# A change to a kernel

A Trainium2 kernel in raw Bass. Each change is traced through the code before it is run; then its result is given, and at the end why.

## The inputs

From the reference program:

~~~python
D_MODEL = 1024
BATCH = 1
SEQ = 512
DEPTH = 1
DEC_BATCH = 1
DEC_SEQ = 256
PAST_LEN = 128
SSM_EXPAND = 2
D_INNER = SSM_EXPAND * D_MODEL
SSM_HEAD_DIM = 64
SSM_HEADS = D_INNER // SSM_HEAD_DIM
SSM_GROUPS = 8
HEADS_PER_GROUP = SSM_HEADS // SSM_GROUPS
D_STATE = 128
CONV_K = 5
CHUNK = 128
CONV_CH = D_INNER + 2 * SSM_GROUPS * D_STATE
DT_MIN = 1e-3
DT_MAX = 1e-1
POOL_WIDTH = D_MODEL
POOL_WINDOWS = (2, 4, 8, 16)
POOL_GROUPS = len(POOL_WINDOWS)
POOL_GROUP_DIM = POOL_WIDTH // POOL_GROUPS
N_EXPERTS = 16
CAPACITY_FACTOR = 2
EXPERT_FF = 2816
EPS = 1e-6
IN_COLS = D_INNER + CONV_CH + 2 * SSM_HEADS + POOL_WIDTH + 2 * D_MODEL
kernel_name = "hybrid_ssd_pool_ec_encoder"
~~~

The reference program's inputs, by name, type and shape:

~~~text
x_prompt: float32 [1, 512, 1024]
x_sample: float32 [1, 256, 1024]
norm_mix_w: float32 [1, 1024]
w_in: float32 [1, 1024, 9280]
conv_w: float32 [1, 5, 4096]
conv_b: float32 [1, 4096]
dt_bias_f: float32 [1, 32]
dt_bias_b: float32 [1, 32]
a_log_f: float32 [1, 32]
a_log_b: float32 [1, 32]
d_skip: float32 [1, 32]
ssm_norm_w: float32 [1, 2048]
w_ssm_out: float32 [1, 2048, 1024]
w_pool: float32 [1, 4, 256, 256]
pool_scale: float32 [1, 1024]
w_o: float32 [1, 1024, 1024]
norm_ffn_w: float32 [1, 1024]
w_router: float32 [1, 1024, 16]
w_gate: float32 [1, 16, 1024, 2816]
w_up: float32 [1, 16, 1024, 2816]
w_down: float32 [1, 16, 2816, 1024]
norm_final_w: float32 [1024]
~~~

## The kernel

This version passes the check below. Parts that the changes do not touch are left out, as marked.

~~~python
from contextlib import ExitStack
import concourse.bass as bass
from concourse import mybir
F32 = mybir.dt.float32
F32R = mybir.dt.float32r
I32 = mybir.dt.int32
ALU = mybir.AluOpType
ACT = mybir.ActivationFunctionType
AX_X = mybir.AxisListType.X
P = 128
D = 1024
KD = D // P
SEQS = (512, 256)
T = sum(SEQS)
NT = T // P
NTP = SEQS[0] // P
G = 8
H = 4
HD = 64
GW = H * HD
NH = 2 * G * H
# ... lines 22 to 27 stand in the diff
POOL_IN = PB + SEQS[0] + 2 * PB + SEQS[1] + PB
E = 16
CAPS = tuple(2 * s // E for s in SEQS)
SLOTS = sum(CAPS)
FT = 2816 // P
UNITS = (2,) * 5 + (1,) + (2,) * 5 + (1,)
NU = len(UNITS)
RAW = 3
UT = max(UNITS)
UW = UT * P * (2 * KD + KD)
# ... lines 38 to 43 stand in the diff
BWD_STATE = {2: 0, 1: 1, 0: 2, 4: 3}
def chunk_col(c):
    return c * P + (4 if c >= NTP else 0)
def heads(ap):
    return ap.rearrange("p (h w) -> p h w", h=H)
def per_head(ap):
    return ap.unsqueeze(2).to_broadcast([P, H, HD])
class Steps:
    def __init__(self, eng, sem, base=0):
        self.eng, self.sem, self.base, self.n = eng, sem, base, 0
    def __call__(self, ins):
        ins.then_inc(self.sem, 1)
        self.n += 1
        self.eng.wait_ge(self.sem, self.base + self.n)
class Alloc:
    def __init__(self, nc, ctx):
        self.nc, self.ctx = nc, ctx
    def sb(self, name, shape, dt=F32):
        return self.ctx.enter_context(self.nc.sbuf_tensor(name, shape, dt))
    def ps(self, name, shape):
        return self.ctx.enter_context(self.nc.psum_tensor(name, shape, F32))
    def sem(self, name):
        return self.ctx.enter_context(self.nc.semaphore(name))
    def sems(self, *names):
        return [self.sem(n) for n in names]
def prepare(nc, A, cst, hT, head_tab, acs):
    with ExitStack() as ctx:
        a = Alloc(nc, ctx)
        ident, tri_f, tri_b, ones, neg_half = cst
# ... lines 73 to 80 left out
        bias = a.sb("bias", [P, NH])
# ... lines 82 to 93 left out
        m_x, m_xT, m_small, m_const, m_acs = a.sems("m_x", "m_xT", "m_small", "m_const", "m_acs")
        s_ssq, s_rstd, s_diag, s_bc, s_hT = a.sems("s_ssq", "s_rstd", "s_diag", "s_bc", "s_hT")
        s_dt, s_dve, s_act, s_cum, s_cumT, s_copy = a.sems("s_dt", "s_dve", "s_act", "s_cum", "s_cumT", "s_copy")
        s_neg, s_absv, s_ones, s_dA, s_de = a.sems("s_neg", "s_absv", "s_ones", "s_dA", "s_de")
# ... lines 98 to 124 left out
        def _(act):
# ... lines 126 to 139 left out
            act.activation(e[:], e[:], ACT.Exp).then_inc(s_act, 1)
            for d, src in enumerate((p_bc, p_T)):
                act.wait_ge(s_cumT, d + 1)
                act.activation(acT[:, d].rearrange("r c l -> r (c l)"), src[0:G * H, 0:T], ACT.Copy).then_inc(s_copy, 1)
            act.wait_ge(s_de, 1)
            act.activation(v[:], v[:], ACT.Exp).then_inc(s_act, 1)
            act.activation(z[:], acum[:], ACT.Exp).then_inc(s_act, 1)
            act.activation(q[:], tot[:], ACT.Exp).then_inc(s_act, 1)
        @block.tensor
        def _(pe):
# ... lines 150 to 153 left out
            mm.then_inc(s_bc, 1)
            pe.wait_ge(s_hT, KD)
            pe.wait_ge(m_small, 16)
            for c in range(NT):
                for k in range(KD):
                    mm = pe.matmul(cum(p_dt)[:, c, :], hT[:, k, c * P:(c + 1) * P], wdt[:, k, :],
                                   start=(k == 0), stop=(k == KD - 1))
            mm.then_inc(s_dt, 1)
            pe.wait_ge(s_dA, 3)
            for c in range(NT):
                for t, w in ((p_f, tri_f), (p_b, tri_b), (p_tot, ones)):
                    mm = pe.matmul(cum(t)[:, c, :], w[:], dA[:, c, :], start=True, stop=True)
            mm.then_inc(s_cum, 1)
            for d, (t, w) in enumerate(((p_bc, tri_f), (p_T, tri_b))):
                for c in range(NT):
                    mm = pe.matmul(t[0:G * H, c * P:(c + 1) * P], dAd[:, d, c, :], w[:],
                                   start=True, stop=True)
                mm.then_inc(s_cumT, 1)
        @block.vector
        def _(dve):
            dve.wait_ge(m_const, 96)
            dve.wait_ge(s_rstd, 2)
            for c in range(NT):
                ins = dve.tensor_scalar(diag[:, c, :], ident[:], rstd[:, c:c + 1], None, ALU.mult)
            ins.then_inc(s_diag, 1)
            dve.wait_ge(m_xT, 16)
            dve.wait_ge(s_bc, 1)
            for k in range(KD):
                dve.scalar_tensor_tensor(out=hT[:, k, :], in0=xT[:, k, :], scalar=nmix[:, k:k + 1],
                                         in1=p_bc[:, 0:T], op0=ALU.mult, op1=ALU.mult).then_inc(s_hT, 1)
# ... lines 184 to 211 left out
            dve.tensor_tensor(v[:], tot[:], acum[:], ALU.subtract).then_inc(s_de, 1)
            dve.tensor_copy(head_tab[:, :, ACUM], by_group(acum[:]))
# ... lines 214 to 218 left out
            dve.tensor_copy(head_tab[:, :, DC], by_group(q[:]))
def mixer(nc, A, cst, hT, head_tab, acs, ys):
    with ExitStack() as ctx:
# ... lines 222 to 234 stand in the diff
        xtok = a.sb("xtok", [P, NT, GW])
        btok = a.sb("btok", [P, NT, P])
        cbm = a.sb("cbm", [P, NT, 2, P])
        xdt = a.sb("xdt", [P, NT, 2, GW])
# ... lines 239 to 246 stand in the diff
        sqj = a.sb("sqj", [P, GW])
        ssq = a.sb("ssqg", [P, NT])
        rstd = a.sb("rstdg", [P, NT])
        yt = a.sb("yt", [P, 2, T])
        pp = [a.ps(f"pp{i}", [P, 1024]) for i in range(2)]
# ... lines 252 to 263 stand in the diff
        s_tr, s_xb, s_cbm, s_ct, s_xdt = a.sems("s_tr", "s_xb", "s_cbm", "s_ct", "s_xdt")
        s_ust, s_stm, s_st = a.sems("s_ust", "s_stm", "s_st")
        s_seg, s_exp, s_m, s_y = a.sems("s_seg", "s_exp", "s_m", "s_y")
        s_ycs, s_yc, s_yz = a.sems("s_ycs", "s_yc", "s_yz")
        s_sq, s_rs, s_yn, s_yt, s_yte = a.sems("s_sq", "s_rs", "s_yn", "s_yt", "s_yte")
        def is0(g):
            return isinstance(g, int) and g == 0
        block = ctx.enter_context(nc.Block())
# ... lines 272 to 278 stand in the diff
            with sp.Fori(1, G) as g:
                for j in range(4):
                    sp.wait_ge(s_proj, 6 * g + (j - 5))
                    sp.dma_start(wx[:, j], A["w_x"][g, j]).then_inc(s_wx[j], 16)
                sp.wait_ge(s_proj, 6 * g)
                sp.dma_start(wz[:], A["w_z"][g]).then_inc(s_wz, 16)
# ... lines 285 to 298 stand in the diff
                pool.sem_inc(s_go, 1)
                for lo, hi in ((0, NTP), (NTP, NT)):
                    col = chunk_col(lo)
                    ins = pool.tensor_copy(ct[:, lo:hi, :].rearrange("p c n -> p (c n)"),
                                           u[:, 3, col:col + (hi - lo) * P])
                ins.then_inc(s_ct, 1)
# ... lines 305 to 320 stand in the diff
                rs = Steps(pool, s_rs, 2 * gs)
                rs(pool.tensor_scalar(ssq[:], ssq[:], 1.0 / GW, EPS, ALU.mult, ALU.add))
                rs(pool.tensor_tensor(rstd[:], ssq[:], neg_half[:], ALU.pow))
            pool.memset(pad[:], 0.0).then_inc(s_zero, 1)
            ssd(0)
            with pool.Fori(1, G) as gs:
                ssd(gs)
        @block.scalar
# ... lines 329 to 338 stand in the diff
                    act.wait_ge(s_u, 4 * g + (j - 1))
                act.activation(th[:, j % 2, :], u[:, j, :], ACT.Tanh).then_inc(s_tanh, 1)
            def tanh_z(g, j):
# ... lines 342 to 361 stand in the diff
                    act.wait_ge(s_rs, 2 * gs)
# ... lines 363 to 472 stand in the diff
                    pe.matmul(poff[:, 0, :], ct[:, c, :], st[:, FWD_STATE[c], 0, :], start=True, stop=True)
                if c in BWD_STATE:
                    pe.matmul(poff[:, 1, :], ct[:, c, :], st[:, BWD_STATE[c], 1, :], start=True, stop=True)
# ... lines 476 to 520 stand in the diff
                if j == 0 and not is0(g):
                    dve.wait_ge(s_tr, 6 * g)
                    dve.wait_ge(s_ct, g)
# ... lines 524 to 533 stand in the diff
                        tap(ins)
                ins.then_inc(s_conv, 1)
            def silu(g, j):
                dve.wait_ge(s_tanh, 4 * g + (j + 1))
                dve.wait_ge(s_conv, 4 * g + (j + 1))
                dve.scalar_tensor_tensor(out=u[:, j, :], in0=th[:, j % 2, :], scalar=1.0, in1=u[:, j, :],
                                         op0=ALU.add, op1=ALU.mult).then_inc(s_u, 1)
            def gate(g, j):
                lo, hi = (0, NTP) if j == 4 else (NTP, NT)
                dve.wait_ge(s_zt, 2 * g + (j - 3))
                flat = zs[:, lo:hi, :].rearrange("p c w -> p (c w)")
                dve.scalar_tensor_tensor(out=flat, in0=flat, scalar=1.0, in1=pp[j % 2][:, 0:(hi - lo) * GW],
                                         op0=ALU.add, op1=ALU.mult).then_inc(s_zs, 1)
            def conv_params(g):
                if not is0(g):
                    dve.wait_ge(s_conv, 4 * g)
                dve.tensor_scalar(conv_par[:].unsqueeze(1), conv_tab[:, bass.ds(g, 1), :], 0.5, None, ALU.mult)\
                   .then_inc(s_cpar, 1)
                dve.wait_ge(s_cpar, g + 1)
# ... lines 553 to 601 stand in the diff
                dve.wait_ge(s_xdt, 6 * gs + (c + 1))
                dirs = [d for d, have in enumerate((FWD_STATE, BWD_STATE)) if c in have]
                for d in dirs:
                    ins = dve.tensor_tensor(heads(off[:, d, :]), heads(poff[:, d, :]),
# ... lines 606 to 612 stand in the diff
                dve.wait_ge(s_yc, 6 * gs + (c + 1))
                dve.wait_ge(s_zs, 2 * gs + 2)
                dve.scalar_tensor_tensor(out=y[:, c, :], in0=y[:, c, :], scalar=0.5, in1=zs[:, c, :],
                                         op0=ALU.mult, op1=ALU.mult).then_inc(s_yz, 1)
            def normed(gs):
                dve.wait_ge(s_rs, 2 * gs + 2)
                dve.wait_ge(s_yz, 6 * gs + NT)
                for c in range(NT):
# ... lines 621 to 670 stand in the diff
            for j in range(4):
                conv(0, j)
                silu(0, j)
            gate(0, 4)
            gate(0, 5)
            both(1, 0)
            with dve.Fori(2, G) as g:
                both(g, g - 1)
            both(None, G - 1)
def merge(nc, A, hT, ys, mT):
    with ExitStack() as ctx:
        a = Alloc(nc, ctx)
        yT = a.sb("yT", [P, G, 2, T])
        wg = a.sb("wg", [P, 6, KD, P])
# ... lines 685 to 690 stand in the diff
        pooled = a.sb("pooled", [P, 2, T])
        ya = a.sb("ya", [P, 2, T])
        ta = a.sb("ta", [P, 2, T])
# ... lines 694 to 700 stand in the diff
        s_mm, s_ev, s_zero, s_win, s_pool, s_half, s_out, s_mg = a.sems(
            "q_mm", "q_ev", "q_zero", "q_win", "q_pool", "q_half", "q_out", "q_mg")
        U, YA, GA, MX, GB = range(5)
        steps = sum(len(WINDOWS[:q + 1]) for q in range(NQ))
        block = ctx.enter_context(nc.Block())
# ... lines 706 to 711 stand in the diff
                        order = (U, GA, GB)[j // 2]
                        sp.wait_ge(s_mm, 10 * (q - 1) + 2 * order + j % 2 + 1)
                    sp.dma_start(wg[:, j], A["w_g"][q, j]).then_inc(s_wg[j], 16)
                    if j == 1:
# ... lines 716 to 719 left out
                        if q == 0:
                            sp.dma_start(yT[:], ys.rearrange("g p i t -> p g i t")).then_inc(m_y, 16)
# ... lines 722 to 726 left out
                        sp.dma_start(icnt[:], A["icnt"][q].partition_broadcast(P)).then_inc(m_ic, 16)
        @block.tensor
        def _(pe):
            n = 0
            def product(lhs, rhs, count):
# ... lines 732 to 734 left out
                for n0, n1 in ((0, SEQS[0]), (SEQS[0], T)):
                    for k in range(count):
                        mm = pe.matmul(pq[n % 4][:, n0:n1], lhs(k), rhs(k)[:, n0:n1],
                                       start=(k == 0), stop=(k == count - 1))
                mm.then_inc(s_mm, 1)
                n += 1
            for q in range(NQ):
# ... lines 742 to 748 stand in the diff
                for i in range(2):
                    pe.wait_ge(s_wg[2 + i], 16 * (q + 1))
                    product(lambda k: wg[:, 2 + i, k, :], lambda k: hT[:, k, :], KD)
# ... lines 752 to 759 left out
        def _(act):
# ... lines 761 to 763 left out
            for q in range(NQ):
                for kind in range(5):
# ... lines 766 to 769 left out
                    for i in range(2):
                        act.wait_ge(s_mm, n + 1)
                        src = pq[n % 4]
                        if kind == U:
                            act.activation(up[:, i, PB:PB + SEQS[0]], src[:, 0:SEQS[0]], ACT.Copy)
                            ins = act.activation(up[:, i, 3 * PB + SEQS[0]:3 * PB + T], src[:, SEQS[0]:T], ACT.Copy)
                        elif kind == YA:
                            ins = act.activation(ya[:, i, :], src[:, 0:T], ACT.Copy)
                        elif kind == MX:
                            ins = act.activation(mx[:, i, :], src[:, 0:T], ACT.Copy,
                                                 scale=pscale[:, 2 * q + i:2 * q + i + 1])
                        else:
                            dst = ta if kind == GA else tb
                            ins = act.activation(dst[:, i, :], src[:, 0:T], ACT.Tanh, scale=0.5)
                        ins.then_inc(s_ev, 1)
                        n += 1
        @block.gpsimd
        def _(pool):
            pool.memset(up[:], 0.0).then_inc(s_zero, 1)
            done = 0
            for q in range(NQ):
# ... lines 791 to 794 left out
                for s in range(q + 1):
# ... lines 796 to 800 left out
                    pool.tensor_tensor(dst[:, :, 0:length], src[:, :, 0:length], src[:, :, shift:shift + length],
                                       ALU.add).then_inc(s_win, 1)
                    done += 1
                    src = dst
        @block.vector
# ... lines 806 to 811 stand in the diff
                dve.wait_ge(s_win, done)
                dve.wait_ge(s_ev, 10 * q + 2)
                dve.wait_ge(m_ic, 16 * (q + 1))
# ... lines 815 to 817 left out
                parts = ((0, SEQS[0], PB), (SEQS[0], T, 3 * PB))
                for lo, hi, border in parts:
                    n = hi - lo
                    ins = dve.tensor_tensor(pooled[:, :, lo:hi], src[:, :, lo + border - half:lo + border - half + n],
                                            icnt[:, lo:hi].unsqueeze(1).to_broadcast([P, 2, n]), ALU.mult)
                ins.then_inc(s_out, 1)
                chained += 1
                dve.wait_ge(s_out, chained)
                for lo, hi, border in parts:
                    ins = dve.tensor_tensor(pooled[:, :, lo:hi], pooled[:, :, lo:hi],
                                            up[:, :, lo + border:hi + border], ALU.subtract)
                ins.then_inc(s_pool, 1)
                dve.wait_ge(s_ev, 10 * q + 2 * GA + 2)
                ins = dve.scalar_tensor_tensor(out=ya[:], in0=ta[:], scalar=1.0, in1=ya[:], op0=ALU.add, op1=ALU.mult)
                ins.then_inc(s_out, 1)
                dve.wait_ge(s_ev, 10 * q + 2 * GB + 2)
                ins = dve.scalar_tensor_tensor(out=mx[:], in0=tb[:], scalar=1.0, in1=mx[:], op0=ALU.add, op1=ALU.mult)
                ins.then_inc(s_out, 1)
                chained += 2
                dve.wait_ge(s_out, chained)
                dve.scalar_tensor_tensor(out=mT[:, 2 * q:2 * q + 2, :], in0=ya[:], scalar=0.5, in1=mx[:],
                                         op0=ALU.mult, op1=ALU.add).then_inc(s_mg, 1)
def router(nc, A, cst, mT, h2, xa, idx, aff):
    with ExitStack() as ctx:
        a = Alloc(nc, ctx)
        ident, tri_f, tri_b, ones, neg_half = cst
# ... lines 844 to 856 left out
        ROWS = 32 + E
# ... lines 858 to 873 left out
        m_c, s_st, r_wo = a.sems("m_c", "r_st", "r_wo")
        s_x = a.sems("r_x0", "r_x1")
        s_xa = a.sems("r_xa0", "r_xa1")
        s_h2 = a.sems("r_h20", "r_h21")
        s_o, s_x2, s_sq, s_rs, s_h, s_t, s_ht, s_l, s_pr, s_mx, s_e = a.sems(
            "r_o", "r_x2", "r_sq", "r_rs", "r_h", "r_t", "r_ht", "r_l", "r_pr", "r_mx", "r_e")
        s_c, s_pb, s_pt, s_ch, s_pos, s_posT, s_oh, s_ia, s_init = a.sems(
# ... lines 881 to 1054 left out
        ident = cst[0]
# ... lines 1056 to 1086 left out
        turned = p_x[:].rearrange("p (k s) -> p k s", k=KD)[:, :, 0:SLOTS]
# ... lines 1088 to 1223 left out
            def turn(e, u):
                n = NU * e + u
                pe.wait_ge(s_hid, n + 3)
                pe.wait_ge(s_hl, n + 1)
                for i in range(UNITS[u]):
                    mm = pe.transpose(p_h[u % 2][:, i * SLOTS:(i + 1) * SLOTS], hid[:, u % 2, i * P:(i + 1) * P],
                                      ident[0:SLOTS, 0:SLOTS])
                mm.then_inc(s_t, 1)
# ... lines 1232 to 1314 left out
    ys = nc.dram_tensor("ys", (G, P, 2, T), F32).ap()
# ... lines 1316 to 1319 left out
        cst = [a.sb(n, [P, P]) for n in ("ident", "tri_f", "tri_b", "ones")] + [a.sb("neg_half", [P, NT])]
# ... lines 1321 to 1324 left out
            hT = m.sb("hT", [P, KD, T])
# ... lines 1326 to 1334 left out
def kernel(**inputs):
# ... lines 1336 to 1359 left out
    nw = w["ssm_norm_w"][0].reshape(G, 2, P).transpose(2, 0, 1)
    skip = np.broadcast_to(w["d_skip"][0].reshape(1, G, H), (P, G, H))
    gate = w["w_gate"][0].reshape(E, KD, P, FT, P)
# ... lines 1363 to 1376 left out
    for win in WINDOWS:
        for s in SEQS:
            pos = np.arange(s)
            n = np.clip(pos + win - win // 2, 0, s) - np.clip(pos - win // 2, 0, s)
            counts.append(1.0 / n)
    arrays = {
        "x": x.reshape(NT, P, D),
        "xT": x.T.reshape(KD, P, T).transpose(1, 0, 2),
        "norm_mix": w["norm_mix_w"][0].reshape(KD, P).T,
        "w_dt": dtw.transpose(0, 1, 3, 2, 4).reshape(P, KD, NH),
        "dt_bias": by_head(w["dt_bias_f"][0], w["dt_bias_b"][0]),
        "a_log": by_head(w["a_log_f"][0], w["a_log_b"][0]),
# ... lines 1389 to 1395 stand in the diff
        "pool_scale": w["pool_scale"][0].reshape(KD, P).T,
        "w_o": w["w_o"][0].reshape(KD, P, D).transpose(1, 0, 2),
        "norm_ffn": w["norm_ffn_w"][0],
        "w_router": w["w_router"][0].reshape(KD, P, E).transpose(1, 0, 2),
        "w_e": w_e,
        "norm_final": w["norm_final_w"],
        "ident": np.eye(P, dtype=np.float32),
        "tri_f": tri.T,
# ... lines 1404 to 1410 left out
    A = {k[3:]: nc.dram_tensor(k, v.shape, _mybir.dt.from_np(v.dtype), kind="ExternalInput").ap()
         for k, v in arrays.items()}
# ... lines 1413 to 1416 left out
~~~

## The check

Each version is built for the chip and then run in the instruction-level simulator with its race detector on. The run must end, and the outputs must be finite and agree with the reference within bounds. A version can fail by a data race, a semaphore race, a deadlock, NaN or inf, wrong values, a read of memory that it has not written, or a refusal by the build. The simulator fills memory that was never written with NaN and refuses most reads of bytes that still belong to an earlier tile.

## Change 1, to the kernel above

~~~diff
--- before.py
+++ after.py
@@ -22,6 +22,7 @@
 TAPS = 5
 CONV_IN = 2 + SEQS[0] + 4 + SEQS[1] + 2
 CONV_OUT = CONV_IN - (TAPS - 1)
+PARTS = 4 * 3 + NT
 NQ = 4
 WINDOWS = (2, 4, 8, 16)
 PB = 8
@@ -38,6 +39,7 @@
 EPS = 1e-6
 ACUM, DT, DTDE, DS, DC = range(5)
 LOG_TERMS = 9
+DEC = 3
 STATE_STEPS = ((0, 3), (1, 2), (2, 1), (4, 5))
 STATE_FROM = (None, 0, 1, None)
 FWD_STATE = {1: 0, 2: 1, 3: 2, 5: 3}
@@ -222,13 +224,13 @@
         a = Alloc(nc, ctx)
         ident, tri_f, tri_b, ones, neg_half = cst
         conv_tab = a.sb("conv_tab", [P, G, 4 * (TAPS + 1)])
-        out_tab = a.sb("out_tab", [P, G, 2 + H])
+        skip_tab = a.sb("skip_tab", [P, G, H])
         conv_par = a.sb("conv_par", [P, 4 * (TAPS + 1)])
-        out_par = a.sb("out_par", [P, 2 + H])
+        skip = a.sb("skip", [P, H])
         head_par = a.sb("head_par", [P, 5, NT, 2 * H])
         wx = a.sb("wx", [P, 4, KD, P])
         wz = a.sb("wz", [P, KD, GW])
-        pad = a.sb("pad", [P, 4, CONV_IN])
+        pad = a.sb("pad", [P, 2, CONV_IN])
         u = a.sb("u", [P, 4, CONV_OUT])
         th = a.sb("th", [P, 2, CONV_OUT])
         ct = a.sb("ct", [P, NT, P])
@@ -239,8 +241,7 @@
         xw = a.sb("xw", [P, NT, 2, GW])
         st = a.sb("st", [P, len(STATE_STEPS), 2, GW])
         stt = a.sb("stt", [P, 2, GW])
-        bc = a.sb("bc", [P, 2, 2, H, P])
-        dec = a.sb("dec", [P, 2, 2, H, P])
+        dec = a.sb("dec", [P, DEC, 2, H, P])
         zs = a.sb("zs", [P, NT, GW])
         y = a.sb("y", [P, NT, GW])
         off = a.sb("off", [P, 2, GW])
@@ -252,12 +253,12 @@
         ptr = a.ps("ptr", [P, 3, P])
         pst = a.ps("pst", [P, 2, GW])
         poff = a.ps("poff", [P, 2, GW])
-        pdy = a.ps("pdy", [P, 2 * GW])
-        pdg, pyt = pdy[:, 0:GW], pdy[:, GW:2 * GW]
-        pcb = pdy[:, 0:P]
+        pdg = a.ps("pdg", [P, GW])
+        pyt = pst[:, 0, :]
+        pcb = (pdg[:, 0:P], poff[:, 0, 0:P])
         m_par, s_wz, s_ysp = a.sems("m_par", "s_wz", "s_ysp")
         s_wx = a.sems(*[f"s_wx{j}" for j in range(4)])
-        s_bc = a.sems("s_bc0", "s_bc1")
+        s_bc = a.sems(*[f"s_bc{i}" for i in range(DEC)])
         s_zero, s_go, s_hpar, s_cpar = a.sems("s_zero", "s_go", "s_hpar", "s_cpar")
         s_proj, s_pad, s_tap, s_conv, s_tanh, s_u = a.sems("s_proj", "s_pad", "s_tap", "s_conv", "s_tanh", "s_u")
         s_zt, s_zs = a.sems("s_zt", "s_zs")
@@ -272,7 +273,7 @@
         @block.sync
         def _(sp):
             sp.dma_start(conv_tab[:], A["conv_tab"]).then_inc(m_par, 16)
-            sp.dma_start(out_tab[:], A["out_tab"]).then_inc(m_par, 16)
+            sp.dma_start(skip_tab[:], A["d_skip"]).then_inc(m_par, 16)
             for j in range(4):
                 sp.dma_start(wx[:, j], A["w_x"][0, j]).then_inc(s_wx[j], 16)
             sp.dma_start(wz[:], A["w_z"][0]).then_inc(s_wz, 16)
@@ -285,14 +286,14 @@
         @block.gpsimd
         def _(pool):
             def load_bc(gs, c):
-                if not (is0(gs) and c < 2):
-                    pool.wait_ge(s_seg, 6 * gs + (c - 1))
-                pool.dma_start(bc[:, c % 2].rearrange("p d h l -> p (d h) l"),
+                if not (is0(gs) and c < DEC):
+                    pool.wait_ge(s_y, 6 * gs + (c - DEC + 1))
+                pool.dma_start(dec[:, c % DEC].rearrange("p d h l -> p (d h) l"),
                                acs[bass.ds(gs * 2 * H, 2 * H), c * P:(c + 1) * P].partition_broadcast(P))\
-                    .then_inc(s_bc[c % 2], 16)
+                    .then_inc(s_bc[c % DEC], 16)
             def ssd(gs):
-                load_bc(gs, 0)
-                load_bc(gs, 1)
+                for c in range(DEC):
+                    load_bc(gs, c)
                 pool.wait_ge(s_u, 4 * gs + 4)
                 if not is0(gs):
                     pool.wait_ge(s_y, 6 * gs)
@@ -305,16 +306,17 @@
                 pool.wait_ge(s_hpar, gs + 1)
                 if not is0(gs):
                     pool.wait_ge(s_ust, 4 * gs)
-                    pool.wait_ge(s_yt, 6 * gs)
                 for c in range(NT):
                     pool.wait_ge(s_xb, 6 * gs + (c + 1))
                     for d in range(2):
                         for dst, kind in ((xdt, DT), (xw, DTDE)):
                             pool.tensor_tensor(heads(dst[:, c, d, :]), heads(xtok[:, c, :]),
                                                per_head(head_par[:, kind, c, d * H:(d + 1) * H]), ALU.mult)
-                    pool.tensor_tensor(heads(y[:, c, :]), heads(xtok[:, c, :]), per_head(out_par[:, 2:2 + H]),
+                    if not is0(gs):
+                        pool.wait_ge(s_yt, 6 * gs + (c - 5))
+                    pool.tensor_tensor(heads(y[:, c, :]), heads(xtok[:, c, :]), per_head(skip[:]),
                                        ALU.mult).then_inc(s_xdt, 1)
-                for c in range(2, NT):
+                for c in range(DEC, NT):
                     load_bc(gs, c)
                 pool.wait_ge(s_sq, 6 * gs + NT)
                 pool.sem_inc(s_go, 1)
@@ -329,10 +331,11 @@
         def _(act):
             def to_pad(g, j):
                 act.wait_ge(s_proj, 6 * g + (j + 1))
-                if not is0(g):
-                    act.wait_ge(s_conv, 4 * g + (j - 3))
-                act.activation(pad[:, j, 2:2 + SEQS[0]], pp[j % 2][:, 0:SEQS[0]], ACT.Copy)
-                act.activation(pad[:, j, 6 + SEQS[0]:6 + T], pp[j % 2][:, SEQS[0]:T], ACT.Copy).then_inc(s_pad, 1)
+                if not (is0(g) and j < 2):
+                    act.wait_ge(s_conv, 4 * g + (j - 1))
+                act.activation(pad[:, j % 2, 2:2 + SEQS[0]], pp[j % 2][:, 0:SEQS[0]], ACT.Copy)
+                act.activation(pad[:, j % 2, 6 + SEQS[0]:6 + T], pp[j % 2][:, SEQS[0]:T], ACT.Copy)\
+                   .then_inc(s_pad, 1)
             def tanh_conv(g, j):
                 act.wait_ge(s_conv, 4 * g + (j + 1))
                 if not (is0(g) and j < 2):
@@ -342,20 +345,27 @@
                 lo, hi = (0, NTP) if j == 4 else (NTP, NT)
                 act.wait_ge(s_proj, 6 * g + (j + 1))
                 if not is0(g):
-                    act.wait_ge(s_yz, 6 * g)
+                    act.wait_ge(s_yz, 6 * g + (hi - NT))
                 act.activation(zs[:, lo:hi, :].rearrange("p c w -> p (c w)"), pp[j % 2][:, 0:(hi - lo) * GW],
                                ACT.Tanh, scale=0.5).then_inc(s_zt, 1)
-            def rows(gs):
-                if not is0(gs):
+            def rows(gs, c):
+                if c == 0 and not is0(gs):
                     act.wait_ge(s_xdt, 6 * gs)
                     act.wait_ge(s_ust, 4 * gs)
-                for c in range(NT):
-                    act.wait_ge(s_tr, 6 * gs + (c + 1))
-                    act.activation(xtok[:, c, :], ptr[:, 0:2, :].rearrange("p a b -> p (a b)"), ACT.Copy)
-                    act.activation(btok[:, c, :], ptr[:, 2, :], ACT.Copy).then_inc(s_xb, 1)
+                act.wait_ge(s_tr, 6 * gs + (c + 1))
+                act.activation(xtok[:, c, :], ptr[:, 0:2, :].rearrange("p a b -> p (a b)"), ACT.Copy)
+                act.activation(btok[:, c, :], ptr[:, 2, :], ACT.Copy).then_inc(s_xb, 1)
             def decay(gs, c):
+                act.wait_ge(s_bc[c % DEC], 16 * NT // DEC * gs + 16 * (c // DEC + 1))
+                act.wait_ge(s_hpar, gs + 1)
+                for d in range(2):
+                    for h in range(H):
+                        x = d * H + h
+                        ins = act.activation(dec[:, c % DEC, d, h, :], dec[:, c % DEC, d, h, :], ACT.Relu,
+                                             scale=-1.0, bias=head_par[:, ACUM, c, x:x + 1])
+                ins.then_inc(s_seg, 1)
                 act.wait_ge(s_seg, 6 * gs + (c + 1))
-                act.activation(dec[:, c % 2], dec[:, c % 2], ACT.Exp).then_inc(s_exp, 1)
+                act.activation(dec[:, c % DEC], dec[:, c % DEC], ACT.Exp, scale=-1.0).then_inc(s_exp, 1)
             def square(gs, c):
                 act.wait_ge(s_yz, 6 * gs + (c + 1))
                 if c == 0 and not is0(gs):
@@ -363,110 +373,122 @@
                 if not (is0(gs) and c == 0):
                     act.wait_ge(s_sq, 6 * gs + c)
                 act.activation(sqj[:], y[:, c, :], ACT.Square, accum_out=ssq[:, c:c + 1]).then_inc(s_sq, 1)
-            def y_out(gs):
-                act.wait_ge(s_hpar, gs + 1)
-                if not is0(gs):
-                    act.wait_ge(s_ysp, 16 * gs)
-                for c in range(NT):
-                    act.wait_ge(s_yt, 6 * gs + (c + 1))
-                    for i in range(2):
-                        ins = act.activation(yt[:, i, c * P:(c + 1) * P], pyt[:, i * P:(i + 1) * P], ACT.Copy,
-                                             scale=out_par[:, i:i + 1])
-                    ins.then_inc(s_yte, 1)
-                act.wait_ge(s_yte, 6 * gs + NT)
-                act.dma_start(ys[gs], yt[:]).then_inc(s_ysp, 16)
-            def both(g, gs):
-                rows(gs)
+            def y_out(gy, c):
+                if c == 0 and not is0(gy):
+                    act.wait_ge(s_ysp, 16 * gy)
+                act.wait_ge(s_yt, 6 * gy + (c + 1))
+                act.activation(yt[:, :, c * P:(c + 1) * P], pyt.rearrange("p (i n) -> p i n", i=2), ACT.Copy)\
+                   .then_inc(s_yte, 1)
+                if c == NT - 1:
+                    act.wait_ge(s_yte, 6 * gy + NT)
+                    act.dma_start(ys[bass.ds(gy, 1)].rearrange("o p i t -> p (o i) t"), yt[:]).then_inc(s_ysp, 16)
+            def both(g, gs, gy):
+                def turned(c):
+                    if gy is not None:
+                        y_out(gy, c)
+                    rows(gs, c)
+                def ahead(step, j):
+                    if g is not None:
+                        step(g, j)
+                turned(0)
+                turned(1)
                 decay(gs, 0)
+                turned(2)
+                ahead(to_pad, 0)
+                turned(3)
                 decay(gs, 1)
-                if g is not None:
-                    to_pad(g, 0)
-                    tanh_conv(g, 0)
-                    to_pad(g, 1)
+                turned(4)
+                turned(5)
+                ahead(to_pad, 1)
+                decay(gs, 2)
+                ahead(tanh_conv, 0)
+                ahead(tanh_conv, 1)
+                ahead(to_pad, 2)
+                ahead(tanh_conv, 2)
+                decay(gs, 3)
                 square(gs, 0)
-                decay(gs, 2)
-                if g is not None:
-                    tanh_conv(g, 1)
+                decay(gs, 4)
+                ahead(to_pad, 3)
                 square(gs, 1)
-                decay(gs, 3)
-                if g is not None:
-                    to_pad(g, 2)
+                ahead(tanh_conv, 3)
+                decay(gs, 5)
                 square(gs, 2)
-                decay(gs, 4)
-                if g is not None:
-                    tanh_conv(g, 2)
                 square(gs, 3)
-                decay(gs, 5)
-                if g is not None:
-                    to_pad(g, 3)
+                ahead(tanh_z, 4)
                 square(gs, 4)
-                if g is not None:
-                    tanh_conv(g, 3)
                 square(gs, 5)
-                if g is not None:
-                    tanh_z(g, 4)
-                y_out(gs)
-                if g is not None:
-                    tanh_z(g, 5)
+                ahead(tanh_z, 5)
             act.wait_ge(s_zero, 1)
             for j in range(4):
                 to_pad(0, j)
                 tanh_conv(0, j)
             tanh_z(0, 4)
             tanh_z(0, 5)
-            both(1, 0)
+            both(1, 0, None)
             with act.Fori(2, G) as g:
-                both(g, g - 1)
-            both(None, G - 1)
+                both(g, g - 1, g - 2)
+            both(None, G - 1, G - 2)
+            for c in range(NT):
+                y_out(G - 1, c)
             act.wait_ge(s_ysp, 16 * G)
         @block.tensor
         def _(pe):
-            def project(g, j):
-                if j >= 2:
-                    pe.wait_ge(s_pad, 4 * g + (j - 1))
-                elif not is0(g):
-                    pe.wait_ge(s_zs, 2 * g + (j - 1))
+            def project(g, n):
+                j, part = divmod(n, 3) if n < 12 else ((4, n - 12) if n < 16 else (5, n - 16))
+                last = part == (2, 2, 2, 2, 3, 1)[j]
+                if part == 0:
+                    if j >= 2:
+                        pe.wait_ge(s_pad, 4 * g + (j - 1))
+                    elif not is0(g):
+                        pe.wait_ge(s_zs, 2 * g + (j - 1))
+                    if j < 4:
+                        pe.wait_ge(s_wx[j], 16 * g + 16)
+                    else:
+                        pe.wait_ge(s_wz, 16 * g + 16)
                 if j < 4:
-                    pe.wait_ge(s_wx[j], 16 * g + 16)
-                    for n0, n1 in ((0, SEQS[0]), (SEQS[0], T)):
-                        for k in range(KD):
-                            mm = pe.matmul(pp[j % 2][:, n0:n1], wx[:, j, k, :], hT[:, k, n0:n1],
-                                           start=(k == 0), stop=(k == KD - 1))
+                    n0, n1 = (SEQS[0], T) if last else (0, SEQS[0])
+                    ks = range(KD) if last else range(part * KD // 2, (part + 1) * KD // 2)
+                    for k in ks:
+                        mm = pe.matmul(pp[j % 2][:, n0:n1], wx[:, j, k, :], hT[:, k, n0:n1],
+                                       start=(k == 0), stop=(k == KD - 1))
                 else:
-                    pe.wait_ge(s_wz, 16 * g + 16)
-                    lo, hi = (0, NTP) if j == 4 else (NTP, NT)
-                    for c in range(lo, hi):
-                        for k in range(KD):
-                            mm = pe.matmul(pp[j % 2][:, (c - lo) * GW:(c - lo + 1) * GW],
-                                           hT[:, k, c * P:(c + 1) * P], wz[:, k, :],
-                                           start=(k == 0), stop=(k == KD - 1))
-                mm.then_inc(s_proj, 1)
-            def turn(gs):
-                pe.wait_ge(s_u, 4 * gs + 4)
-                for c in range(NT):
-                    if not (is0(gs) and c == 0):
-                        pe.wait_ge(s_xb, 6 * gs + c)
-                        pe.wait_ge(s_cbm, 6 * gs + c)
-                    col = chunk_col(c)
-                    for j in range(3):
-                        pe.transpose(ptr[:, j, :], u[:, j, col:col + P], ident[:])
-                    if c == 0 and not is0(gs):
+                    c = part + (0 if j == 4 else NTP)
+                    for k in range(KD):
+                        mm = pe.matmul(pp[j % 2][:, part * GW:(part + 1) * GW],
+                                       hT[:, k, c * P:(c + 1) * P], wz[:, k, :],
+                                       start=(k == 0), stop=(k == KD - 1))
+                if last:
+                    mm.then_inc(s_proj, 1)
+            def turn(gs, c):
+                if c == 0:
+                    pe.wait_ge(s_u, 4 * gs + 4)
+                    if not is0(gs):
+                        pe.wait_ge(s_yc, 6 * gs)
+                if not (is0(gs) and c == 0):
+                    pe.wait_ge(s_xb, 6 * gs + c)
+                if not (is0(gs) and c < 2):
+                    pe.wait_ge(s_cbm, 6 * gs + (c - 1))
+                col = chunk_col(c)
+                for j in range(3):
+                    pe.transpose(ptr[:, j, :], u[:, j, col:col + P], ident[:])
+                pe.matmul(pcb[c % 2], u[:, 2, col:col + P], u[:, 3, col:col + P], start=True, stop=True)\
+                  .then_inc(s_tr, 1)
+            def states(gs, k):
+                if k == 0:
+                    pe.wait_ge(s_xdt, 6 * gs + NT)
+                    pe.wait_ge(s_xb, 6 * gs + NT)
+                    if not is0(gs):
                         pe.wait_ge(s_yte, 6 * gs)
-                    pe.matmul(pcb, u[:, 2, col:col + P], u[:, 3, col:col + P], start=True, stop=True)\
-                      .then_inc(s_tr, 1)
-            def states(gs):
-                pe.wait_ge(s_xdt, 6 * gs + NT)
-                pe.wait_ge(s_xb, 6 * gs + NT)
-                for k, chunks in enumerate(STATE_STEPS):
-                    if not (is0(gs) and k == 0):
-                        pe.wait_ge(s_st, 4 * gs + k)
-                    for d, c in enumerate(chunks):
-                        mm = pe.matmul(pst[:, d, :], btok[:, c, :], xw[:, c, d, :], start=True, stop=True)
-                    mm.then_inc(s_ust, 1)
+                if not (is0(gs) and k == 0):
+                    pe.wait_ge(s_st, 4 * gs + k)
+                for d, c in enumerate(STATE_STEPS[k]):
+                    mm = pe.matmul(pst[:, d, :], btok[:, c, :], xw[:, c, d, :], start=True, stop=True)
+                mm.then_inc(s_ust, 1)
             def output(gs, c):
                 if c == 0:
                     pe.wait_ge(s_ct, gs + 1)
                     pe.wait_ge(s_st, 4 * gs + 4)
+                    pe.wait_ge(s_cbm, 6 * gs + NT)
                 if not (is0(gs) and c == 0):
                     pe.wait_ge(s_yc, 6 * gs + c)
                 if c in FWD_STATE:
@@ -476,45 +498,37 @@
                 pe.wait_ge(s_m, 6 * gs + (c + 1))
                 for h in range(H):
                     for d in range(2):
-                        mm = pe.matmul(pdg[:, h * HD:(h + 1) * HD], dec[:, c % 2, d, h, :],
+                        mm = pe.matmul(pdg[:, h * HD:(h + 1) * HD], dec[:, c % DEC, d, h, :],
                                        xdt[:, c, d, h * HD:(h + 1) * HD], start=(d == 0), stop=(d == 1))
                 mm.then_inc(s_y, 1)
-            def turn_y(gs):
-                pe.wait_ge(s_yn, gs + 1)
+            def turn_y(gy, c):
+                if c == 0:
+                    pe.wait_ge(s_yn, gy + 1)
+                    pe.wait_ge(s_st, 4 * gy + 4)
+                if not (is0(gy) and c == 0):
+                    pe.wait_ge(s_yte, 6 * gy + c)
+                for i in range(2):
+                    mm = pe.transpose(pyt[:, i * P:(i + 1) * P], y[:, c, i * P:(i + 1) * P], ident[:])
+                mm.then_inc(s_yt, 1)
+            def both(g, gs, gy):
+                steps = []
                 for c in range(NT):
-                    if not (is0(gs) and c == 0):
-                        pe.wait_ge(s_yte, 6 * gs + c)
-                    for i in range(2):
-                        mm = pe.transpose(pyt[:, i * P:(i + 1) * P], y[:, c, i * P:(i + 1) * P], ident[:])
-                    mm.then_inc(s_yt, 1)
-            def both(g, gs):
-                turn(gs)
-                if g is not None:
-                    project(g, 0)
-                states(gs)
-                if g is not None:
-                    project(g, 1)
-                output(gs, 0)
-                output(gs, 1)
-                if g is not None:
-                    project(g, 2)
-                output(gs, 2)
-                output(gs, 3)
-                if g is not None:
-                    project(g, 3)
-                output(gs, 4)
-                output(gs, 5)
-                if g is not None:
-                    project(g, 4)
-                turn_y(gs)
-                if g is not None:
-                    project(g, 5)
-            for j in range(6):
-                project(0, j)
-            both(1, 0)
+                    steps.append([(turn, gs, c)] if gy is None else [(turn_y, gy, c), (turn, gs, c)])
+                steps += [[(states, gs, k)] for k in range(len(STATE_STEPS))]
+                steps += [[(output, gs, c)] for c in range(NT)]
+                for n in range(PARTS):
+                    for step, group, m in steps[n] if n < len(steps) else ():
+                        step(group, m)
+                    if g is not None:
+                        project(g, n)
+            for n in range(PARTS):
+                project(0, n)
+            both(1, 0, None)
             with pe.Fori(2, G) as g:
-                both(g, g - 1)
-            both(None, G - 1)
+                both(g, g - 1, g - 2)
+            both(None, G - 1, G - 2)
+            for c in range(NT):
+                turn_y(G - 1, c)
         @block.vector
         def _(dve):
             def conv(g, j):
@@ -524,10 +538,10 @@
                 dve.wait_ge(s_pad, 4 * g + (j + 1))
                 w0 = j * (TAPS + 1)
                 tap = Steps(dve, s_tap, (TAPS - 1) * (4 * g + j))
-                tap(dve.tensor_scalar(u[:, j, :], pad[:, j, 0:CONV_OUT], conv_par[:, w0:w0 + 1],
+                tap(dve.tensor_scalar(u[:, j, :], pad[:, j % 2, 0:CONV_OUT], conv_par[:, w0:w0 + 1],
                                       conv_par[:, w0 + TAPS:w0 + TAPS + 1], ALU.mult, ALU.add))
                 for k in range(1, TAPS):
-                    ins = dve.scalar_tensor_tensor(out=u[:, j, :], in0=pad[:, j, k:k + CONV_OUT],
+                    ins = dve.scalar_tensor_tensor(out=u[:, j, :], in0=pad[:, j % 2, k:k + CONV_OUT],
                                                    scalar=conv_par[:, w0 + k:w0 + k + 1], in1=u[:, j, :],
                                                    op0=ALU.mult, op1=ALU.add)
                     if k < TAPS - 1:
@@ -553,49 +567,39 @@
             def head_params(gs):
                 if not is0(gs):
                     dve.wait_ge(s_xdt, 6 * gs)
-                    dve.wait_ge(s_yte, 6 * gs)
-                dve.tensor_copy(out_par[:].unsqueeze(1), out_tab[:, bass.ds(gs, 1), :])
+                    dve.wait_ge(s_exp, 6 * gs)
+                dve.tensor_copy(skip[:].unsqueeze(1), skip_tab[:, bass.ds(gs, 1), :])
                 dve.tensor_copy(head_par[:].rearrange("p k c x -> p (k c x)").unsqueeze(1),
                                 head_tab[:].rearrange("p g k c x -> p g (k c x)")[:, bass.ds(gs, 1), :])\
                    .then_inc(s_hpar, 1)
                 dve.wait_ge(s_hpar, gs + 1)
-            def masked_cb(gs):
-                for c in range(NT):
-                    dve.wait_ge(s_tr, 6 * gs + (c + 1))
-                    dve.tensor_tensor(cbm[:, c, 0, :], pcb, tri_f[:], ALU.mult)
-                    dve.tensor_tensor(cbm[:, c, 1, :], pcb, tri_b[:], ALU.mult).then_inc(s_cbm, 1)
-            def seg(gs, c):
-                dve.wait_ge(s_bc[c % 2], 48 * gs + 16 * (c // 2 + 1))
-                if not (is0(gs) and c < 2):
-                    dve.wait_ge(s_y, 6 * gs + (c - 1))
-                for d in range(2):
-                    for h in range(H):
-                        ins = dve.tensor_scalar(dec[:, c % 2, d, h, :], bc[:, c % 2, d, h, :],
-                                                head_par[:, ACUM, c, d * H + h:d * H + h + 1], 0.0,
-                                                ALU.subtract, ALU.min)
-                ins.then_inc(s_seg, 1)
+            def masked_cb(gs, c):
+                dve.wait_ge(s_tr, 6 * gs + (c + 1))
+                if c == 0 and not is0(gs):
+                    dve.wait_ge(s_m, 6 * gs)
+                dve.tensor_tensor(cbm[:, c, 0, :], pcb[c % 2], tri_f[:], ALU.mult)
+                dve.tensor_tensor(cbm[:, c, 1, :], pcb[c % 2], tri_b[:], ALU.mult).then_inc(s_cbm, 1)
             def decayed(gs, c):
                 dve.wait_ge(s_exp, 6 * gs + (c + 1))
                 dve.wait_ge(s_cbm, 6 * gs + (c + 1))
                 for d in range(2):
-                    ins = dve.tensor_tensor(dec[:, c % 2, d], dec[:, c % 2, d],
+                    ins = dve.tensor_tensor(dec[:, c % DEC, d], dec[:, c % DEC, d],
                                             cbm[:, c, d, :].unsqueeze(1).to_broadcast([P, H, P]), ALU.mult)
                 ins.then_inc(s_m, 1)
-            def carry(gs):
-                if not is0(gs):
+            def carry(gs, k):
+                if k == 0 and not is0(gs):
                     dve.wait_ge(s_y, 6 * gs)
-                for k, chunks in enumerate(STATE_STEPS):
-                    dve.wait_ge(s_ust, 4 * gs + (k + 1))
-                    if STATE_FROM[k] is None:
-                        dve.tensor_copy(st[:, k], pst[:]).then_inc(s_st, 1)
-                        continue
-                    dve.wait_ge(s_st, 4 * gs + k)
-                    for d, c in enumerate(chunks):
-                        ins = dve.tensor_tensor(heads(stt[:, d, :]), heads(st[:, STATE_FROM[k], d, :]),
-                                                per_head(head_par[:, DC, c, d * H:(d + 1) * H]), ALU.mult)
-                    ins.then_inc(s_stm, 1)
-                    dve.wait_ge(s_stm, 2 * gs + k)
-                    dve.tensor_tensor(st[:, k], stt[:], pst[:], ALU.add).then_inc(s_st, 1)
+                dve.wait_ge(s_ust, 4 * gs + (k + 1))
+                if STATE_FROM[k] is None:
+                    dve.tensor_copy(st[:, k], pst[:]).then_inc(s_st, 1)
+                    return
+                dve.wait_ge(s_st, 4 * gs + k)
+                for d, c in enumerate(STATE_STEPS[k]):
+                    ins = dve.tensor_tensor(heads(stt[:, d, :]), heads(st[:, STATE_FROM[k], d, :]),
+                                            per_head(head_par[:, DC, c, d * H:(d + 1) * H]), ALU.mult)
+                ins.then_inc(s_stm, 1)
+                dve.wait_ge(s_stm, 2 * gs + k)
+                dve.tensor_tensor(st[:, k], stt[:], pst[:], ALU.add).then_inc(s_st, 1)
             N_YCS = sum(2 + (c in FWD_STATE) + (c in BWD_STATE) - 1 for c in range(NT))
             def combine(gs, c, ycs):
                 dve.wait_ge(s_y, 6 * gs + (c + 1))
@@ -606,7 +610,7 @@
                                             per_head(head_par[:, DS, c, d * H:(d + 1) * H]), ALU.mult)
                 ins.then_inc(s_ycs, 1)
                 ycs.n += 1
-                ycs(dve.tensor_tensor(y[:, c, :], y[:, c, :], pdg, ALU.add))
+                ycs(dve.tensor_tensor(y[:, c, :], y[:, c, :], pdg[:], ALU.add))
                 for d in dirs[:-1]:
                     ycs(dve.tensor_tensor(y[:, c, :], y[:, c, :], off[:, d, :], ALU.add))
                 dve.tensor_tensor(y[:, c, :], y[:, c, :], off[:, dirs[-1], :], ALU.add).then_inc(s_yc, 1)
@@ -621,50 +625,46 @@
                     ins = dve.tensor_scalar(y[:, c, :], y[:, c, :], rstd[:, c:c + 1], None, ALU.mult)
                 ins.then_inc(s_yn, 1)
             def both(g, gs):
+                ycs = Steps(dve, s_ycs, N_YCS * gs)
+                def ahead(step, j):
+                    if g is not None:
+                        step(g, j)
                 if g is not None:
                     conv_params(g)
                 head_params(gs)
-                ycs = Steps(dve, s_ycs, N_YCS * gs)
-                masked_cb(gs)
-                seg(gs, 0)
-                seg(gs, 1)
-                if g is not None:
-                    conv(g, 0)
-                carry(gs)
+                masked_cb(gs, 0)
+                masked_cb(gs, 1)
                 decayed(gs, 0)
-                if g is not None:
-                    silu(g, 0)
+                masked_cb(gs, 2)
+                masked_cb(gs, 3)
                 decayed(gs, 1)
+                masked_cb(gs, 4)
+                masked_cb(gs, 5)
+                ahead(conv, 0)
+                carry(gs, 0)
+                ahead(silu, 0)
+                carry(gs, 1)
+                decayed(gs, 2)
+                ahead(conv, 1)
+                carry(gs, 2)
+                ahead(silu, 1)
+                carry(gs, 3)
+                ahead(conv, 2)
+                ahead(silu, 2)
                 combine(gs, 0, ycs)
-                seg(gs, 2)
-                if g is not None:
-                    conv(g, 1)
+                decayed(gs, 3)
                 combine(gs, 1, ycs)
-                seg(gs, 3)
-                decayed(gs, 2)
-                if g is not None:
-                    silu(g, 1)
-                decayed(gs, 3)
+                ahead(conv, 3)
+                decayed(gs, 4)
                 combine(gs, 2, ycs)
-                seg(gs, 4)
-                if g is not None:
-                    conv(g, 2)
+                ahead(silu, 3)
+                decayed(gs, 5)
                 combine(gs, 3, ycs)
-                seg(gs, 5)
-                decayed(gs, 4)
-                if g is not None:
-                    silu(g, 2)
-                decayed(gs, 5)
+                ahead(gate, 4)
                 combine(gs, 4, ycs)
-                if g is not None:
-                    conv(g, 3)
                 combine(gs, 5, ycs)
-                if g is not None:
-                    silu(g, 3)
-                    gate(g, 4)
+                ahead(gate, 5)
                 normed(gs)
-                if g is not None:
-                    gate(g, 5)
                 assert ycs.n == N_YCS
             dve.wait_ge(m_par, 32)
             conv_params(0)
@@ -685,6 +685,7 @@
         ws = a.sb("ws", [P, 2, 2 * G, P])
         wpl = a.sb("wpl", [P, 2, 2 * P])
         pscale = a.sb("pscale", [P, KD])
+        nw = a.sb("nw", [P, 2 * G])
         icnt = a.sb("icnt", [P, T])
         up = a.sb("up", [P, 2, POOL_IN])
         win = [a.sb(f"win{i}", [P, 2, POOL_IN]) for i in range(2)]
@@ -694,7 +695,7 @@
         mx = a.sb("mx", [P, 2, T])
         tb = a.sb("tb", [P, 2, T])
         pq = [a.ps(f"pq{i}", [P, 1024]) for i in range(4)]
-        m_y, m_ps, m_ic = a.sems("m_y", "m_ps", "m_ic")
+        m_y, m_ps, m_ic, m_nw, s_yn = a.sems("m_y", "m_ps", "m_ic", "m_nw", "q_yn")
         s_wg = a.sems(*[f"s_wg{j}" for j in range(6)])
         s_ws = a.sems("s_ws0", "s_ws1")
         s_wp = a.sem("s_wp")
@@ -706,6 +707,7 @@
         @block.sync
         def _(sp):
             sp.dma_start(pscale[:], A["pool_scale"]).then_inc(m_ps, 16)
+            sp.dma_start(nw[:], A["ssm_norm"]).then_inc(m_nw, 16)
             for q in range(NQ):
                 for j in range(6):
                     if q:
@@ -742,7 +744,7 @@
                 for i in range(2):
                     pe.wait_ge(s_wg[i], 16 * (q + 1))
                     product(lambda k: wg[:, i, k, :], lambda k: hT[:, k, :], KD)
-                pe.wait_ge(m_y, 16)
+                pe.wait_ge(s_yn, 2 * G)
                 for i in range(2):
                     pe.wait_ge(s_ws[i], 16 * (q + 1))
                     product(lambda k: ws[:, i, k, :], lambda k: yT[:, k // 2, k % 2, :], 2 * G)
@@ -806,6 +808,11 @@
         def _(dve):
             dve.wait_ge(m_ps, 16)
             dve.tensor_scalar(pscale[:], pscale[:], 0.5, None, ALU.mult).then_inc(s_half, 1)
+            dve.wait_ge(m_nw, 16)
+            dve.wait_ge(m_y, 16)
+            for i in range(2 * G):
+                dve.tensor_scalar(yT[:, i // 2, i % 2, :], yT[:, i // 2, i % 2, :], nw[:, i:i + 1], None, ALU.mult)\
+                   .then_inc(s_yn, 1)
             done = chained = merged = 0
             for q in range(NQ):
                 done += q + 1
@@ -1389,7 +1396,8 @@
         "w_x": np.concatenate([xs, b, c], axis=3).transpose(2, 3, 0, 1, 4),
         "w_z": z.transpose(2, 0, 1, 3),
         "conv_tab": conv_tab,
-        "out_tab": np.concatenate([nw, skip], axis=2),
+        "d_skip": skip,
+        "ssm_norm": nw.reshape(P, 2 * G),
         "w_g": np.concatenate(pool_in, axis=3).transpose(2, 3, 0, 1, 4),
         "w_s": w["w_ssm_out"][0].reshape(2 * G, P, KD, P).transpose(2, 1, 0, 3),
         "w_p": w["w_pool"][0].reshape(NQ, 2, P, 2 * P).transpose(0, 2, 1, 3),
~~~

### Trace

1. Hunks in order.
 - Constants `PARTS = 18` and `DEC = 3`.
 - `out_tab`/`out_par` become `skip_tab`/`skip`; `pad` drops to 2 slots; `bc` goes and `dec` gets 3 slots.
 - PSUM: `pdg` alone; `pyt` moves into `pst`; `pcb` alternates between `pdg` and `poff`. `s_bc` becomes three semaphores.
 - GpSimd: `load_bc` writes `dec` directly behind `s_y`; the `y` write waits on `s_yt` per chunk.
 - ScalarE: `to_pad` uses two slots, `rows` is per chunk, `decay` does Relu then Exp, `y_out` lags a group, `both` is reordered.
 - TensorE: `project` is cut into 18 parts interleaved with turn/states/output; `turn_y` lags.
 - VectorE: `seg` is gone, `masked_cb` and `carry` are per chunk or step, `both` is reordered.
 - `merge`: `nw`, and a scaling of `yT` with `s_yn`. Host arrays `d_skip` and `ssm_norm`.

2. `pad` with 2 slots. `to_pad(g, j)` waits `s_conv >= 4g + (j-1)`. For j=2 that is 4g+1, so conv(g,0) has read slot 0. For j=0 it is 4g-1, which is conv(g-1,2). The zero borders keep their positions in both slots. The reuse is covered by that wait.

3. Does `dec` reuse hold? `load_bc(gs,c)` waits `s_y >= 6gs + (c-2)`. Chunk c-3 raises exactly that value in `output`. For c=0 in a later group it is 6gs-2, which is chunk 3 of the previous group, same slot. `s_bc[c % 3]` gets two increments of 16 per group. ScalarE waits `16 * NT // DEC * gs + 16 * (c // DEC + 1)`, that is 32gs+16 or 32gs+32. The second DMA on one semaphore is issued only after the first was consumed, so no counts mix.

4. Arithmetic of `decay`. Relu with scale -1 and bias ACUM gives max(acum - bc, 0); Exp with scale -1 gives exp(min(bc - acum, 0)), the old value. The Exp waits on `s_seg` from the last Relu, and ScalarE is a strict FIFO by the Trainium skill's TensorE page. `head_par` is rewritten only after `s_exp >= 6*gs` and `s_xdt >= 6*gs`.

5. PSUM sharing. `turn(gs,c)` writes `pcb[c % 2]` after `s_cbm >= 6gs+c-1`, so chunk c-2 has been read; VectorE meanwhile reads the other bank. At c=0, `s_yc >= 6*gs` clears `pdg` and `poff`. `output` at c=0 waits `s_cbm >= 6gs+6`. `turn_y` waits `s_st >= 4*gy+4` before writing `pst`, and `states` waits `s_yte >= 6*gs`. No unordered access to one bank shows here, the hazard the skill's PSUM page calls a collision.

6. `y` reuse. GpSimd waits `s_yt >= 6gs + (c-5)`, equal to 6(gs-1)+c+1, which is the transpose of that chunk. In `both`, `turn_y` precedes `turn` for each chunk, so the dependence points backwards.

7. Progress of the first `both(1, 0, None)`, g=1, gs=0, start. TensorE list indices: 0 to 5 are turn, 6 to 9 are states 0 to 3, 10 to 15 are output 0 to 5. At each n the listed step comes first and then `project(g, n)`. Project parts 0 to 11 cover j=0 to 3, parts 12 to 15 cover j=4, 16 and 17 cover j=5. `s_proj` rises only at the last part: n=2, 5, 8, 11, 15, 17. Group 0 leaves `s_proj` at 6, `s_zt` at 2 and `s_zs` at 2.

8. n=0 to 9. turn(2) needs `s_cbm >= 1` and `s_xb >= 2`, available. `to_pad(1,0)` needs `s_proj >= 7`, met at n=2. turn(4) needs `s_cbm >= 3`, from masked_cb(2), which VectorE reaches after decayed(0), fed by decay(0) after turned(1). states(0) needs `s_xdt >= 6`. Project n=6 needs `s_pad >= 5`, from to_pad(1,0); n=9 needs 6, from to_pad(1,1). The carries answer `s_st` 1 to 4, with conv fed by to_pad and silu fed by tanh_conv between them in the same order. This part advances.

9. n=10 to 12. output(0,0) raises `s_y` to 1, and load_bc(3) refills slot 0. combine(0) raises `s_yc` to 1, so output 1 goes at n=11, where `s_proj` becomes 10. ScalarE runs square 0, decay 4, to_pad 3; VectorE runs combine 1, conv 3, decayed 4. output 2 at n=12 needs `s_yc >= 2`, `s_m >= 3`: met. Project 12 needs `s_pad >= 7`: met by to_pad(1,2).

10. n=13 and 14. output 3 needs `s_yc >= 3` from combine 2: met. output 4 needs `s_yc >= 4` from combine 3 and `s_m >= 5` from decayed 4: met. VectorE has now passed `combine(gs, 3, ycs)`, leaving `s_yc = 4`, and its next call is `ahead(gate, 4)`.

11. Does n=15 advance? TensorE first runs `output(0, 5)`, whose line is `pe.wait_ge(s_yc, 6 * gs + c)`, so it waits `s_yc >= 5`. Only `combine(gs, 4, ycs)` raises that, and VectorE has it after `gate(1, 4)`. That gate waits `s_zt >= 2 * g + (j - 3)` = 3. `s_zt` stands at 2, and the third increment is `tanh_z(1, 4)` on ScalarE. That waits `s_proj >= 6 * g + (j + 1)` = 11. `s_proj` stands at 10; the eleventh comes from `project(1, 15)`, the last part of j=4 (`part == 3`). That call stands behind output(0, 5) in TensorE's stream. The circle is closed: TensorE waits for VectorE, VectorE for ScalarE, ScalarE for TensorE.

12. Could a count escape the circle? `s_yc` is incremented once per combine, with no other printed writer. `tanh_z` carries its increment on its own activation. Each engine's waits stand in its program, so TensorE cannot reach part 15 first. The other wait of tanh_z, `s_yz >= 6g - 2` = 4, is met by combine 3, so it does not alter this. The same circle would occur for every later g.

13. Remaining places, briefly. `nw` in `merge` is loaded behind `m_nw` before use. `yT` is scaled after `m_y`, and the products wait `s_yn >= 16`, 2G increments. `skip_tab` is loaded under `m_par`, whose total of 32 is unchanged. In `y_out` the merged dim `(o i)` has o of size 1. The SBUF sum of the mixer shrinks (`bc` and two `pad` slots gone, one `dec` slot added). None of these fails earlier.

14. Weighing. The circle of step 11 lies in `both(1, 0, None)`, outside any loop, and is met on every schedule. No race, unwritten read or refusal was found before it. The forecast is a run that stops with TensorE at output(0,5), VectorE at gate(1,4) and ScalarE at tanh_z(1,4).

Verdict before the run: it deadlocks (chance of passing: 3 in 100).

### Result

The version deadlocked.

~~~text
DeadlockException: Deadlock detected!
simulate(): machine quiescent with 41 timeline(s) still parked — deadlock:
  core 0 I-1419: parked on SemWait { wait: SyncWait { sync_type: semaphore, id: 156, ant_name: Some("s_yc"), wait_mode: sem_ge_imm, wait_value: Some(5), wait_reg: None }, receive_overhead_ns: 29 }
  core 0 I-2180: parked on SemWait { wait: SyncWait { sync_type: semaphore, id: 141, ant_name: Some("s_zt"), wait_mode: sem_ge_imm, wait_value: Some(3), wait_reg: None }, receive_overhead_ns: 7 }
  core 0 I-392: parked on SemWait { wait: SyncWait { sync_type: semaphore, id: 158, ant_name: Some("s_sq"), wait_mode: sem_ge_imm, wait_value: Some(6), wait_reg: None }, receive_overhead_ns: 8 }
[cut]
~~~

## Trying a fix

Step 11 found this circle. The three printed waits match it: `s_yc` 5 is `output(0, 5)`, `s_zt` 3 is `gate(1, 4)`, and `s_sq` 6 is GpSimd starved behind them; the cut list hides ScalarE's. The repair runs `combine(gs, 4, ycs)` before the gate, keeping TensorE's interleaving.

~~~diff
--- before.py
+++ after.py
@@ -661,6 +661,6 @@
                 decayed(gs, 5)
                 combine(gs, 3, ycs)
+                combine(gs, 4, ycs)
                 ahead(gate, 4)
-                combine(gs, 4, ycs)
                 combine(gs, 5, ycs)
                 ahead(gate, 5)
~~~

`combine(gs, 4, ycs)` needs only `s_y` 5 from output 4 at n=14, so `s_yc` reaches 5, output 5 runs, part 15 raises `s_proj` to 11, and `tanh_z(1, 4)` frees the gate. Counts and chunks of `zs` are unchanged, and `s_yz` increments stay in VectorE's order. Later groups follow the same order. The risk is a race or wrong value hidden until now in the lagged `turn_y`, the shared PSUM banks or `merge`; none was found in the printed lines. Chance of passing: 88 in 100.

The patched version passed the check.

The run confirms that the swap ends the deadlock; it was made in the simulator, not on a chip. It cures the fault and adds no wait, giving up only gate 4's place ahead of combine 4. "needs only `s_y` 5" is false: combine 4 also waits `s_xdt` 5, `s_zs` 2 and VectorE's own counts, all reachable. Running `project(g, 15)` before output 5 on TensorE is another place to mend.

## Why change 1 failed

The rule comes from the code: each engine meets its waits in program order, so a consumer must not stand before work that its producer's engine needs first. The kernel before the change called `gate(g, 4)` after `combine(gs, 5, ycs)`, and TensorE ran both last outputs before `project(g, 4)`, which protected these lines. A chip would hang too, since these waits stand in the instruction streams (not run).

The trace in hindsight. The forecast was right. Step 11 decided it, and step 12 closed the way out: the printed lines hold no other increment of `s_yc`. The recounted values in steps 7 to 10 (`s_proj` 10 after part 11, `s_pad` 5, 6 and 7, `s_yc` 4) agree with the code.

Step 5's "VectorE meanwhile reads the other bank" rests on how the allocator places `pdg` and `poff`, which is not printed. The failing run by itself settles nothing about what it had not reached, since it stopped in the first `both`; the patched version keeps the lines of steps 2 to 6, and the check found no fault in them. The trace named no second fault, and the patched version showed none.

To carry over. When a producer's work is cut into parts interleaved with another group's steps, and consumers are reordered, find the part that raises each semaphore and list what stands before it on its engine; a consumer placed before work that those earlier steps need closes a circle.
